# A change to a kernel

A Trainium2 kernel in raw Bass. Each change is traced through the code before it is run; then its result is given, and at the end why.

## The inputs

From the reference program:

~~~python
D_MODEL = 1024
BATCH = 1
SEQ = 512
DEPTH = 1
D_MIX = 2 * D_MODEL
D_POOL = D_MIX // 2
D_MLSTM = D_MIX - D_POOL
POOL_WINDOWS = (2, 4, 8, 16)
N_POOL_GROUPS = len(POOL_WINDOWS)
POOL_GROUP_DIM = D_POOL // N_POOL_GROUPS
N_HEADS = 4
HEAD_DIM = D_MLSTM // N_HEADS
QKV_BLOCK = 4
N_QKV_BLOCKS = D_MLSTM // QKV_BLOCK
CONV_WIDTH = 5
CHUNK = 128
N_DIRS = 2
EPS = 1e-6
NEG_INF = -1e30
DEPTH_2 = 2
N_MIXERS = 2
HEAD_DIM_2 = 64
ROPE_THETA = 10000.0
NORM_EPS = 1e-6
NSA_HEADS = 16
NSA_KV_HEADS = 4
CMP_LEN = 32
CMP_STRIDE = 16
CMP_HIDDEN = 256
SLC_LEN = 64
SLC_TOPK = 16
WIN_LEN = 512
FORCE_BONUS = 1e4
SLC_Q_CHUNK = 16
NSA_IN_DIM = NSA_HEADS * HEAD_DIM_2 + 6 * NSA_KV_HEADS * HEAD_DIM_2 + 3 * NSA_HEADS
SWA_HEADS = 16
SWA_KV_HEADS = 2
SWA_WINDOW = 128
SWA_IN_DIM = SWA_HEADS * HEAD_DIM_2 + 2 * SWA_KV_HEADS * HEAD_DIM_2
Q_BLOCK = 128
D_FF = 2816
CONV_WIDTH_2 = 3
N_A = (DEPTH_2 + 1) // 2
N_B = DEPTH_2 // 2
_drawn_inputs = setup_inputs
def setup_inputs(seed=0):
    out = dict(first_inputs(seed))
    for name, value in second_inputs(seed + 1).items():
        if name != "x":
            out[name + "_2"] = value
    return out
def setup_inputs(seed=0):
    import zlib
    import numpy as np
    out = dict(_drawn_inputs(seed))
    spreads = {}
    factors = {'conv_b': 3.187,
     'nsa_cmp_pe_2': 6.799,
     'nsa_gate_b_2': 3.787,
     'swa_b_qkv_2': 2.982,
     'swa_sinks_2': 59.28,
     'swa_b_o_2': 23.921,
     'ffn_conv_b_2': 3.977,
     'norm_mix_2': 6.056,
     'norm_ffn_2': 2.712,
     'norm_final_2': 7.768}
    for name, (base, spread) in spreads.items():
        noise = np.random.default_rng([zlib.crc32(name.encode()), seed]).standard_normal(out[name].shape)
        drawn = base * np.exp(spread * noise) if base else spread * noise
        out[name] = __import__('jax').numpy.asarray(drawn.astype(out[name].dtype))
    for name, factor in factors.items():
        out[name] = (out[name] * factor).astype(out[name].dtype)
    return out
~~~

## The kernel

This version passes the check below. Parts that the changes do not touch are left out, as marked.

~~~python
from contextlib import ExitStack
import numpy as np
import concourse.bass as bass
from concourse import mybir
F32 = mybir.dt.float32
F32R = mybir.dt.float32r
BF16 = mybir.dt.bfloat16
ALU = mybir.AluOpType
ACT = mybir.ActivationFunctionType
AX = mybir.AxisListType
P = 128
S = 512
NT = S // P
D = 1024
KT = D // P
EPS = 1e-6
HEADS = 4
HD = 256
# ... lines 19 to 23 left out
DH = 64
NG = 4
CMP = 31
CP = 32
# ... lines 28 to 32 left out
SPL = 2
STAGES = [("in", 32), ("wo_pool", 8), ("wo_m", 8), ("nsa", 21), ("nsa_o", 8), ("gu0", 2 * FT),
          ("down0", FT), ("swa", 10), ("swa_o", 8), ("gu1", 2 * FT), ("down1", FT)]
W0, T0, _w, _t = {}, {}, 0, 0
for _name, _n in STAGES:
    W0[_name], T0[_name] = _w, _t
    _w += _n
    _t += 0 if _name.startswith("down") else _n
NW = _w
IN_ORDER = [t for n in range(8) for t in (2 * n, 2 * n + 1, 16 + n)] + list(range(24, 32))
SWA_ORDER = [9, *range(9)]
IN_AT = {t: p for p, t in enumerate(IN_ORDER)}
def stored(w):
# ... lines 46 to 52 stand in the diff
        _ring = [0, 1, 4, 5] if _name == "nsa" and _j < 16 else RING.get(_name, [0, 1])
        BANK.append(_ring[_j % len(_ring)])
        HELD.append(_last.get(BANK[-1], -1))
        _last[BANK[-1]] = len(BANK) - 1
EDGES = ["wo_pool", "wo_m", "nsa_o", "gu0", "swa_o", "gu1"]
LAST_TILE = {"wo_pool": KT - 1, "wo_m": KT - 1, "nsa_o": KT - 1, "gu0": 2 * FT - 1, "swa_o": KT - 1, "gu1": 2 * FT - 1}
GATED = ["nsa", "gu0", "swa", "gu1"]
LEFT = [4, 5, 6, 7, 2, 3, 0, 1]
def x_left(stage, k):
    return (KT - 1) * EDGES.index(stage) + k + 1
def last_in_bank(bank, stage, n):
    return max((T0[stage] + j for j in range(n) if BANK[T0[stage] + j] == bank), default=-1)
XST = [("in", 8), ("wo_pool", 8), ("wo_m", 8), ("nsa", 8), ("gu0", 8), ("down0", FT),
       ("swa", 8), ("gu1", 8), ("down1", FT)]
# ... lines 67 to 70 left out
COLS, _c = {}, 0
for _name, _n in [("g_in", 8), ("g_out", 8), ("pool_scale", 8), ("conv_w", 40), ("conv_b", 8), ("mh", 8),
                  ("skip", 8), ("b_gates", 1), ("g_mix0", 8), ("g_mix1", 8), ("g_ffn0", 8), ("g_ffn1", 8),
                  ("g_fin", 8), ("b_q", 8), ("b_k", 1), ("b_v", 1), ("b_o", 8), ("fcw0", 3 * FT), ("fcw1", 3 * FT),
                  ("fcb0", FT), ("fcb1", FT), ("pe_k", 32), ("pe_v", 32)]:
    COLS[_name] = _c
    _c += _n
# ... lines 78 to 87 stand in the diff
class Steps:
    def __init__(self, eng, sem):
        self.eng, self.sem, self.n, self.off = eng, sem, 0, 0
    def mark(self, ins):
        ins.then_inc(self.sem, 1)
        self.n += 1
        return self.n
    def wait(self, n=None):
        self.eng.wait_ge(self.sem, self.off + (self.n if n is None else n))
def build(nc, a):
    with ExitStack() as ctx:
        def sb(name, shape, dt=F32):
            return ctx.enter_context(nc.sbuf_tensor("sb_" + name, shape, dt))
        def sem(name):
            return ctx.enter_context(nc.semaphore(name))
        R = sb("resid", [P, KT, S])
        XH = sb("x_hi", [P, KT, S], F32R)
        XL = sb("x_lo", [P, KT, S], F32R)
        raw = sb("raw", [P, RAW, KT, P])
        WH = sb("w_hi", [P, SPL, KT, P], F32R)
        WL = sb("w_lo", [P, SPL, KT, P], F32R)
# ... lines 109 to 112 left out
        identb = sb("identb", [P, P], BF16)
        masks = sb("masks", [P, 3, P], BF16)
# ... lines 115 to 117 left out
        PS = ctx.enter_context(nc.psum_tensor("ps", [P, 8, S], F32))
# ... lines 119 to 136 left out
        H = carve(o_u, NT, 1024)
# ... lines 138 to 166 left out
        QN = carve(o + 2048, KT, S)
# ... lines 168 to 218 left out
        tile_split = sem("tile_split")
        tile_used = sem("tile_used")
# ... lines 221 to 255 left out
        s_mm, nmax, p_exp, pt_mm, pt_d, pt_a, w_ready, w_copied, o_mm, o_done, merged = (
            sem(x) for x in ("s_mm", "nmax", "p_exp", "pt_mm", "pt_d", "pt_a", "w_ready", "w_copied",
# ... lines 258 to 264 left out
        def psum(bank, n=S):
            return PS[:, bank, 0:n]
# ... lines 267 to 269 left out
        def _(sp):
# ... lines 271 to 284 left out
            for w in range(RAW, NW):
                if w == RAW:
                    sp.wait_ge(w0_lo, 1)
                else:
                    sp.wait_ge(tile_split, w - RAW)
# ... lines 290 to 295 left out
        def _(pool):
# ... lines 297 to 300 left out
            def attention_out(stage, units, v0, swa):
                pool.wait_ge(tile_used, W0[stage])
# ... lines 303 to 305 left out
                for u in range(groups):
# ... lines 307 to 309 left out
                    pool.wait_ge(o_done, v0 + n * u + 1)
                    if not swa:
                        step.mark(nc.gpsimd.tensor_tensor(t, t, CO[:, c:c + pairs, at], ALU.add))
                        pool.wait_ge(o_done, v0 + 2 * u + 2)
# ... lines 314 to 316 left out
                    for r in range(pairs):
                        step.mark(nc.gpsimd.tensor_copy(XH[:, c + r, at], t[:, r]))
                        step.wait()
                        nc.gpsimd.tensor_tensor(XL[:, c + r, at], t[:, r], XH[:, c + r, at].bitcast(F32), ALU.subtract
                                                ).then_inc(merged, 1)
# ... lines 322 to 326 left out
            for w in range(1, NW):
# ... lines 328 to 331 left out
                for stage in GATED:
                    if w == W0[stage] + 1:
                        pool.wait_ge(xl_ready, X0[stage] + KT)
# ... lines 335 to 339 left out
                nc.gpsimd.tensor_tensor(WL[:, w % SPL], raw[:, w % RAW], WH[:, w % SPL].bitcast(F32), ALU.subtract
                                        ).then_inc(tile_split, 1)
# ... lines 342 to 351 left out
        def _(act):
# ... lines 353 to 359 left out
            def high(w):
# ... lines 361 to 363 left out
                if w >= SPL:
                    act.wait_ge(tile_used, w - SPL + 1)
                nc.scalar.copy(WH[:, w % SPL], raw[:, w % RAW]).then_inc(hi_made, 1)
# ... lines 367 to 374 left out
            def times_gain(ready, gain, behind=None, order=range(KT)):
                for n, k in enumerate(order):
# ... lines 377 to 379 left out
                    nc.scalar.mul(XH[:, k], R[:, k], col(gain, k)).then_inc(xh_ready, 1)
# ... lines 381 to 411 left out
            act.wait_ge(tile_used, W0["wo_pool"])
            for k in range(KT):
                act.wait_ge(yp_ready, k + 1)
                nc.scalar.copy(XH[:, k], SZ[:, k]).then_inc(xh_ready, 1)
            for j in range(KT):
                act.wait_ge(xl_ready, X0["wo_pool"] + j + 1)
# ... lines 418 to 462 left out
            for h in range(HEADS - 1):
# ... lines 464 to 467 left out
                if h == HEADS - 2:
# ... lines 469 to 471 left out
                    for n in range(12):
                        hh = H[:, n % NT, HD * (n // NT):HD * (n // NT + 1)]
                        nc.scalar.activation(hh, hh, ACT.Identity, scale=rv[:, n:n + 1], bias=mb[:, n:n + 1]).then_inc(xhat, 1)
# ... lines 475 to 482 left out
            def gated_high(k):
                if k < KT - 1:
                    act.wait_ge(x_free, x_left("wo_pool", k))
                else:
                    act.wait_ge(tile_used, W0["wo_m"])
                act.wait_ge(*((ym_ready, k + 1) if k < 6 else (yg_ready, k - 5)))
                nc.scalar.copy(XH[:, k], MZ[:, k]).then_inc(xh_ready, 1)
# ... lines 490 to 499 left out
            def two_squares(k):
                act.wait_ge(freed, T0["wo_m"] + k + 1)
# ... lines 502 to 509 left out
            times_gain(lambda k: (freed, T0["wo_m"] + k + 1), "g_mix0", "wo_m")
# ... lines 511 to 520 left out
            def compressed_tokens(tokens):
                for n in tokens:
                    for hh in range(2):
                        half, to = slice(DH * hh, DH * hh + DH), slice(DH * (n % 2), DH * (n % 2) + DH)
                        tok = VC[half].rearrange("p j (c x) -> p j x c", x=CLEN // 2)
                        out = XB[1][to, n // 2].rearrange("p (j h) c -> p h j c", h=2)
                        nc.scalar.activation(out[:, hh, :, 0:CMP], tok[:, :, n % 16, n // 16:n // 16 + CMP], ACT.Identity,
                                             bias=cols[half, COLS["pe_v"] + n:COLS["pe_v"] + n + 1]).then_inc(xv_ready, 1)
            def hidden(kv, n):
                act.wait_ge(hid_mm, n)
                nc.scalar.activation(HID[kv], PS[:, 2 + kv, 0:2 * P].rearrange("p (a b c) -> p a b c", a=2, b=NG),
                                     ACT.Gelu_apprx_tanh).then_inc(hid_ready, 1)
            for j in range(4, 16):
                high(W0["nsa"] + j + 2)
                if j == 4:
                    act.wait_ge(freed, T0["nsa"] + 2)
# ... lines 537 to 571 left out
            high(W0["nsa_o"])
# ... lines 573 to 576 left out
            high(W0["nsa_o"] + 1)
            values_out(2)
            c_tout(2)
            c_out(1)
            values_out(3)
            c_tout(3)
            c_out(2)
            c_out(3)
            def attention(units, v0, swa, last_query=None):
# ... lines 586 to 608 stand in the diff
                def copy_weight(v):
                    c, pairs, m, i = units[v - v0]
                    act.wait_ge(o_mm, v + 1)
                    if v >= 2:
                        act.wait_ge(o_done, v - 1)
                    nc.scalar.copy(WB[:, v % 2, 0:pairs], PS[:, v % 2, 2 * P:2 * P + P * pairs].rearrange("p (r q) -> p r q", q=P)
                                   ).then_inc(w_copied, 1)
                last = v0 + len(units)
                exps(v0)
                for v in range(v0, last):
                    if v + 1 < last:
                        exps(v + 1)
                    if last_query and v == v0:
                        last_query(0)
                    evac(v)
                    if v > v0:
                        copy_weight(v - 1)
                    if last_query and v == v0 + 1:
                        last_query(1)
                copy_weight(last - 1)
            def residual_squares(stage, q):
                done = lambda k: (freed, T0[stage] + k + 1)
                for k in range(KT - 1):
                    high(W0[stage] + k + 2)
                    square(q, k, done)
            def ffn(layer, q):
# ... lines 635 to 643 left out
                def hidden_high(f):
                    act.wait_ge(mid_ready, layer * FT + f + 1)
                    nc.scalar.copy(XH[:, f % 4], MID[:, f]).then_inc(xh_ready, 1)
# ... lines 647 to 656 left out
                for f in range(FT):
# ... lines 658 to 663 left out
                    if f + 4 < FT:
                        act.wait_ge(tile_used, wd + f + 1)
                        hidden_high(f + 4)
            attention(NSA_UNITS, 0, False)
            residual_squares("nsa_o", 3)
            times_gain(lambda k: (freed, T0["nsa_o"] + k + 1), "g_ffn0", "nsa_o")
# ... lines 670 to 682 left out
            def add_bias(j):
                if j == 0:
                    act.wait_ge(freed, T0["swa"] + 1)
                    b, bias = TB[:, 0], col("b_v")
                else:
                    act.wait_ge(q_scaled, j)
                    b, bias = psum(BANK[T0["swa"] + j]), col("b_k") if j == 1 else col("b_q", j - 2)
# ... lines 690 to 707 left out
            attention(SWA_UNITS, len(NSA_UNITS), True, last_query)
            residual_squares("swa_o", 5)
            times_gain(lambda k: (freed, T0["swa_o"] + k + 1), "g_ffn1", "swa_o")
# ... lines 711 to 719 left out
            nc.scalar.activation(tok_std, PS[:, 4:8, 0], ACT.Sqrt, scale=1.0 / D, bias=eps).then_inc(std_ready, 1)
# ... lines 721 to 729 left out
        def _(dve):
            step = Steps(dve, dve_step)
            def split_rest(x, gain, order=range(KT), at=0):
                for n, k in enumerate(order):
                    dve.wait_ge(xh_ready, X0[x] + at + n + 1)
                    nc.vector.scalar_tensor_tensor(XL[:, k], R[:, k], col(gain, k), XH[:, k].bitcast(F32),
# ... lines 736 to 750 left out
            def product(stage, j):
                dve.wait_ge(tile_used, W0[stage] + j + 1)
                return BANK[T0[stage] + j]
            def lo(stage, k, src):
                dve.wait_ge(xh_ready, X0[stage] + k + 1)
                nc.vector.tensor_tensor(XL[:, k], src, XH[:, k].bitcast(F32), ALU.subtract).then_inc(xl_ready, 1)
            def add_residual(stage, bias=None, tiles=range(KT), behind=None):
                for k in tiles:
                    b = product(stage, k)
# ... lines 760 to 769 left out
            nc.vector.tensor_copy(WH[:, 0], raw[:, 0]).then_inc(w0_hi, 1)
            dve.wait_ge(w0_hi, 1)
            nc.vector.tensor_tensor(WL[:, 0], raw[:, 0], WH[:, 0].bitcast(F32), ALU.subtract).then_inc(w0_lo, 1)
# ... lines 773 to 781 left out
            step.mark(nc.vector.memset(U[:, :, US - UPAD:US], 0.0))
            step.wait()
            def set_up(j):
                if j == 1:
                    dve.wait_ge(consts_in, 16 * 13)
                if 1 <= j <= 3:
# ... lines 788 to 794 stand in the diff
                                            ).then_inc(bdt_ready, 1)
                if j == 4:
                    for dst, src in ((identb[:], ident[:]), (masks[:], masks32), (cmask[:], cmask32)):
                        step.mark(nc.vector.tensor_copy(dst, src))
                if j == 5:
                    for p in px:
# ... lines 801 to 836 left out
            def gate_weights():
                step.mark(nc.vector.tensor_tensor(wg, wg, wqkv.rearrange("p n k o -> p (n k o)").unsqueeze(2)
                                                  .broadcast_to([P, 96, 16]), ALU.mult))
                step.wait()
                step.mark(nc.vector.tensor_reduce(wgm[:, :, 0:16], wg.rearrange("p (x o) g -> p x g o", o=4), AX.X, ALU.add))
                step.wait()
                nc.vector.tensor_tensor(wgm[:, 0:8, 0:16], wgm[:, 0:8, 0:16], wgm[:, 8:16, 0:16], ALU.add).then_inc(bd_ready, 1)
            for p, t in enumerate(IN_ORDER[:3 * KT]):
                if t < 8:
                    conv_tile(p, t)
                elif t < 16:
# ... lines 848 to 862 left out
            for j in range(KT):
                lo("wo_pool", j, SZ[:, j])
# ... lines 865 to 871 left out
            step.mark(nc.vector.scalar_tensor_tensor(lf[64:128], PS[64:128, 6, :], 0.0, t[64:128], ALU.min, ALU.subtract))
# ... lines 873 to 876 left out
            nc.vector.tensor_tensor(A[0:64], PS[0:64, 6, :], F[0:64], ALU.subtract).then_inc(a_ready, 1)
# ... lines 878 to 884 left out
            add_residual("wo_pool", tiles=range(2))
            offs = [[0, 512, 896, 1152], [0, 128, 384, 768]]
            def nearest(h):
                for d in range(2):
# ... lines 889 to 891 left out
                    nc.vector.tensor_tensor(WD[:, d], psum(6 + d).rearrange("p (j t) -> p j t", j=NT),
                                            masks[:, d].unsqueeze(1).broadcast_to([P, NT, P]), ALU.add).then_inc(wd_ready, 1)
# ... lines 894 to 943 left out
            add_residual("wo_pool", tiles=range(2, 4))
# ... lines 945 to 958 left out
                    add_residual("wo_pool", tiles=[4 + h])
# ... lines 960 to 966 left out
            for n in range(12, 16):
                hh = H[:, n % NT, HD * (n // NT):HD * (n // NT + 1)]
                nc.vector.tensor_scalar(hh, hh, mv[:, n, 0:1], rv[:, n:n + 1], ALU.subtract, ALU.mult).then_inc(xhat_last, 1)
            add_residual("wo_pool", tiles=[KT - 2])
# ... lines 971 to 981 left out
            add_residual("wo_pool", tiles=[KT - 1])
# ... lines 983 to 1014 left out
            def compressed_tokens(groups):
                pe0 = COLS["pe_k"]
                for g in groups:
                    half = slice(DH * (g % 2), DH * (g % 2) + DH)
# ... lines 1019 to 1043 left out
            def compressed_keys():
                dve.wait_ge(cmp_mm, 1)
                for odd in range(2):
                    q = slice(DH * odd, DH * odd + DH)
                    nc.vector.tensor_copy(BDK[q, :, CP * odd:CP * odd + CP],
                                          PS[q, 2, 2 * P:3 * P].rearrange("p (g o c) -> p g o c", g=2, o=2)[:, :, odd]
                                          ).then_inc(cmp_ready, 1)
            def compressed_values():
                dve.wait_ge(cmp_mm, 2)
                for r in range(4):
                    q = slice(32 * r, 32 * r + 32)
                    nc.vector.tensor_copy(BDV[q, :, r, :], PS[q, 4, 0:2 * P].rearrange("p (g d) -> p g d", g=2)[:, :, 0:DH]
                                          ).then_inc(cmp_ready, 1)
            for n in range(8):
                rotary(psum(product("nsa", 8 + n)), csr, snr, QN[:, n], float(DH) ** -0.5, t0 + 9 + n)
# ... lines 1059 to 1063 left out
            def c_arg(i):
                s_ = PS[:, 2:4, :].rearrange("p a (r c) -> p a r c", c=P)[:, :, :, 0:2 * CP]
# ... lines 1066 to 1069 left out
                for gp in range(2):
                    step.mark(nc.vector.tensor_reduce(cst[:, 0, 8 * gp:8 * gp + 8],
                                                      s_[:, gp].rearrange("p r (o c) -> p r o c", c=CP), AX.X, ALU.max, negate=True))
# ... lines 1073 to 1075 left out
                for gp in range(2):
                    ins = nc.vector.tensor_tensor(
                        SX[i % 2][:, 8 * gp:8 * gp + 8].rearrange("p (r o) c -> p r o c", o=2),
                        s_[:, gp].rearrange("p r (o c) -> p r o c", c=CP),
                        cst[:, 0, 8 * gp:8 * gp + 8].rearrange("p (r o) -> p r o", o=2).unsqueeze(3).broadcast_to([P, 4, 2, CP]),
# ... lines 1081 to 1085 left out
            def c_norm(i):
                dve.wait_ge(cs_exp, i + 1)
                step.mark(nc.vector.tensor_reduce(cst[:, 1], SX[i % 2], AX.X, ALU.add))
# ... lines 1089 to 1097 left out
                nc.vector.tensor_tensor(SX[i % 2], SX[i % 2], cst[:, 2].unsqueeze(2).broadcast_to([P, HQ, CP]), ALU.mult
# ... lines 1099 to 1102 left out
            nc.vector.tensor_copy(HIDR, HID[1].rearrange("p a (g o) c -> p (a g) (o c)", g=2).unsqueeze(2)
                                  .broadcast_to([P, NG, 2, 2 * CP])).then_inc(kv_ready, 1)
# ... lines 1105 to 1111 left out
            nc.vector.tensor_tensor(GT, psum(7).rearrange("p (t x) -> p t x", x=P)[:, :, 0:48],
                                    rows[:, 0:48].unsqueeze(1).broadcast_to([P, NT, 48]), ALU.add).then_inc(gt_raw, 1)
# ... lines 1114 to 1123 left out
            c_norm(3)
            def attention(units, v0, swa, queries=None):
                def maxima(v):
                    c, pairs, m, i = units[v - v0]
                    n = P * pairs * len(key_tiles(i, swa))
                    dve.wait_ge(s_mm, v + 1)
                    b = 2 + 2 * (v % 2)
# ... lines 1131 to 1154 stand in the diff
                    if v >= 2:
                        dve.wait_ge(o_mm, v - 1)
                    if swa:
                        step.mark(nc.vector.tensor_tensor(inv, total, esk[:, v % 4, :, 0:pairs], ALU.add))
                        step.wait()
                        step.mark(nc.vector.reciprocal(inv, inv))
                        step.wait()
# ... lines 1162 to 1169 left out
                def output(v):
                    c, pairs, m, i = units[v - v0]
                    dve.wait_ge(o_mm, v + 1)
                    u = (v - v0) // (1 if swa else 2)
                    if u >= 2:
                        dve.wait_ge(merged, chunks[u - 2])
                    dve.wait_ge(w_copied, v + 1)
                    nc.vector.tensor_tensor(TO[u % 2][m][:, 0:pairs], PS[:, v % 2, 0:P * pairs].rearrange("p (r q) -> p r q", q=P),
                                            WB[:, v % 2, 0:pairs], ALU.mult).then_inc(o_done, 1)
                chunks, done = [], NT * KT if swa else 0
                for c, pairs, m, i in units:
# ... lines 1181 to 1183 left out
                last = v0 + len(units)
                maxima(v0)
                if queries:
                    queries(0)
                maxima(v0 + 1)
                if queries:
                    queries(1)
                evac(v0)
                weight(v0)
                if queries:
                    queries(2)
                for v in range(v0, last):
                    if v + 2 < last:
                        maxima(v + 2)
                    if v + 1 < last:
                        evac(v + 1)
                        weight(v + 1)
                    if v > v0:
                        output(v - 1)
                output(last - 1)
            def ffn(layer):
                st, t0 = f"gu{layer}", T0[f"gu{layer}"]
# ... lines 1206 to 1209 left out
                def rest(f):
                    dve.wait_ge(xh_ready, X0[f"down{layer}"] + f + 1)
                    nc.vector.tensor_tensor(XL[:, f % 4], MID[:, f], XH[:, f % 4].bitcast(F32), ALU.subtract).then_inc(xl_ready, 1)
# ... lines 1213 to 1239 left out
                for n, k in enumerate(LEFT):
                    if n < KT - 1:
                        dve.wait_ge(down_mm, (KT - 1) * layer + n + 1)
                    else:
                        dve.wait_ge(tile_used, W0[f"down{layer}"] + FT)
# ... lines 1245 to 1249 left out
            add_residual("nsa_o", tiles=range(KT - 1), behind=lambda k: k and add_square(3, k))
            split_rest("gu0", "g_ffn0", range(5))
            add_residual("nsa_o", tiles=[KT - 1])
# ... lines 1253 to 1263 left out
            t0 = T0["swa"]
# ... lines 1265 to 1270 left out
            def turned(j):
                dve.wait_ge(qb_ready, j + 1)
                rotary(psum(BANK[t0 + j]), cs, sn, KS[:, 0] if j == 1 else QN[:, j - 2],
# ... lines 1274 to 1286 left out
            attention(SWA_UNITS, len(NSA_UNITS), True, queries)
            add_residual("swa_o", "b_o", tiles=range(KT - 1), behind=lambda k: k and add_square(5, k))
            split_rest("gu1", "g_ffn1", range(5))
            add_residual("swa_o", "b_o", tiles=[KT - 1])
            split_rest("gu1", "g_ffn1", range(5, KT), 5)
# ... lines 1292 to 1306 left out
        def _(pe):
# ... lines 1308 to 1317 left out
            def wait_bank(t):
                if HELD[t] >= 0:
                    pe.wait_ge(freed, HELD[t] + 1)
            def channel_major(stage, j, n):
                w, t = W0[stage] + j, T0[stage] + j
                wait_bank(t)
                pe.wait_ge(*((hi_made, w) if j == 1 and stage in GATED else (tile_split, w)))
                s = w % SPL
                order = LEFT if stage == "swa" else range(KT)
                if j == 0 and stage != "in" and stage not in MERGED:
                    for n_, k in enumerate(order):
                        pe.wait_ge(xh_ready, X0[stage] + n_ + 1)
                        mm(psum(BANK[t]), WH[:, s, k], XH[:, k], start=(n_ == 0), stop=False)
                        mm(psum(BANK[t]), WL[:, s, k], XH[:, k], start=False, stop=False)
                    for n_, k in enumerate(order):
                        pe.wait_ge(xl_ready, X0[stage] + n_ + 1)
                        ins = mm(psum(BANK[t]), WH[:, s, k], XL[:, k], start=False, stop=(n_ == KT - 1))
                    ins.then_inc(tile_used, 1)
                    return
                if j == 1 and stage in GATED:
                    for x in (XH, XL):
                        for k in range(KT):
                            mm(psum(BANK[t]), WH[:, s, k], x[:, k], start=(x is XH and k == 0), stop=False)
                    pe.wait_ge(tile_split, w)
                    for k in range(KT):
                        ins = mm(psum(BANK[t]), WL[:, s, k], XH[:, k], start=False, stop=(k == KT - 1))
# ... lines 1344 to 1352 stand in the diff
                    mm(out, WH[:, s, k], XH[:, k], start=(k == 0), stop=False)
                    mm(out, WH[:, s, k], XL[:, k], start=False, stop=False)
                    ins = mm(out, WL[:, s, k], XH[:, k], start=False, stop=(k == KT - 1))
                    if LAST_TILE.get(stage) == j and k < KT - 1:
                        ins.then_inc(x_free, 1)
                ins.then_inc(tile_used, 1)
            def first_tile():
                pe.wait_ge(w0_hi, 1)
                for k in range(KT):
                    pe.wait_ge(xh_ready, k + 1)
                    mm(psum(BANK[0]), WH[:, 0, k], XH[:, k], start=(k == 0), stop=False)
                    if k == 0:
                        pe.wait_ge(w0_lo, 1)
                    mm(psum(BANK[0]), WL[:, 0, k], XH[:, k], start=False, stop=False)
                    if k >= 1:
                        pe.wait_ge(xl_ready, k)
                        mm(psum(BANK[0]), WH[:, 0, k - 1], XL[:, k - 1], start=False, stop=False)
                pe.wait_ge(xl_ready, KT)
                ins = mm(psum(BANK[0]), WH[:, 0, KT - 1], XL[:, KT - 1], start=False, stop=True)
                ins.then_inc(tile_used, 1)
            def second_tile():
                pe.wait_ge(hi_made, 1)
                for k in range(KT):
                    mm(psum(BANK[1]), WH[:, 1, k], XH[:, k], start=(k == 0), stop=False)
                for k in range(KT):
                    mm(psum(BANK[1]), WH[:, 1, k], XL[:, k], start=False, stop=False)
                pe.wait_ge(tile_split, 1)
# ... lines 1380 to 1387 stand in the diff
                        channel_major(stage, j, n)
                    if j == (2 if stage in ("in", "swa") else 1) and q is not None:
                        two_norms() if q == 2 else norm(q)
                    if stage == "swa" and j == 0:
                        pe.wait_ge(down_added, KT)
                    if stage == "swa" and j == 4:
                        turn_values(10, TB[:, 0], qb_ready, 1, 5)
                    if stage == "nsa" and j in (13, 14):
                        hidden_product(j - 13)
                    if stage == "in" and j in (10, 12):
                        merge_maps(j // 12)
            def hidden_product(kv):
                pe.wait_ge(*((xv_ready, 64) if kv else (xb_ready, 16)))
                pe.wait_ge(consts_in, 16 * 18)
                for ht in range(2):
                    for m in range(16):
                        ins = mm(PS[:, 2 + kv, P * ht:P * (ht + 1)], CW1[kv][:, m, P * ht:P * (ht + 1)],
                                 XB[kv][:, m].rearrange("p g c -> p (g c)"), start=(m == 0), stop=(m == 15))
                ins.then_inc(hid_mm, 1)
            def compressed_values():
                pe.wait_ge(kv_ready, 1)
                pe.wait_ge(freed, T0["nsa"] + 15)
                for gp in range(2):
                    for ht in range(2):
                        ins = mm(PS[:, 4, P * gp:P * (gp + 1)], HIDR[:, 2 * ht + gp].rearrange("p r c -> p (r c)"),
                                 CW2[:, 1, ht], start=(ht == 0), stop=(ht == 1))
                ins.then_inc(cmp_mm, 1)
            def turn_values(n, src, ready, value, bank_free):
# ... lines 1416 to 1418 left out
                for i in range(NT):
                    ins = nc.tensor.transpose(PS[:, 7, P * i:P * (i + 1)], src[:, P * i:P * (i + 1)], ident[:])
# ... lines 1421 to 1429 left out
            def merge_maps(n):
# ... lines 1431 to 1433 left out
                for j in range(4 * n, 4 * n + 4):
                    ins = mm(PS[:, 7, P * (j % 4):P * (j % 4) + P], BDT[1][:, j], BDT[0][:, j], start=True, stop=True)
                ins.then_inc(qk_mm, 1)
            linear("in", 32, 0)
# ... lines 1438 to 1450 left out
            for j in range(KT):
# ... lines 1452 to 1459 left out
                for i in range(NT):
                    ins = mm(PS[:, 5, P * i:P * (i + 1)], U[:, j, UPAD + P * i:UPAD + P * (i + 1)],
                             BD[2][:, j].rearrange("p a b -> p (a b)"), start=True, stop=True)
                ins.then_inc(vt_mm, 1)
                if j % 2 == 1:
                    for q in range(4):
                        n = j - 1 + q // 2
                        ins = mm(PS[32 * q:32 * q + 32, 7, :], wgm[:, 16 * (q % 2) + n], U[:, n, UPAD:UPAD + S] if q % 2 else C[:, n],
# ... lines 1468 to 1491 left out
            def numerators(h):
# ... lines 1493 to 1496 left out
                for i in range(NT):
# ... lines 1498 to 1500 left out
                    for d in range(2):
                        if i == 0:
                            pe.wait_ge(freed, T0["wo_pool"] + (3 + d if h == 0 else min(4 + h, 6)))
# ... lines 1504 to 1523 left out
            pe.wait_ge(freed, T0["wo_pool"] + 2)
            for n, src in ((0, gr[3]), (1, gr[5])):
                for i in range(NT):
                    ins = nc.tensor.transpose(PS[:, 1, 64 * (4 * n + i):64 * (4 * n + i) + 64], src[0:64, P * i:P * (i + 1)],
                                              ident[0:64, 0:64])
            ins.then_inc(cols_mm, 1)
            channel_major("wo_pool", 2, KT)
            pe.wait_ge(acol_ready, 1)
            channel_major("wo_pool", 3, KT)
            for h in range(HEADS - 1):
# ... lines 1534 to 1536 left out
                if h < HEADS - 2:
                    pe.wait_ge(fwd_out, NT * (h + 1))
                    pe.wait_ge(bwd_out, NT * (h + 1))
                    channel_major("wo_pool", 4 + h, KT)
# ... lines 1541 to 1545 left out
            channel_major("wo_pool", KT - 2, KT)
            for j in range(2, 6):
                turn_head(j)
            channel_major("wo_pool", KT - 1, KT)
# ... lines 1550 to 1552 left out
            linear("wo_m")
            linear("nsa", 16, 2)
            pe.wait_ge(hid_ready, 1)
            for ht in range(2):
                ins = mm(PS[:, 2, 2 * P:3 * P], CW2[:, 0, ht], HID[0][:, ht].rearrange("p g c -> p (g c)"), start=(ht == 0), stop=(ht == 1))
            ins.then_inc(cmp_mm, 1)
            channel_major("nsa", 16, 21)
            compressed_values()
            def c_scores(i):
                if i == 0:
                    pe.wait_ge(freed, T0["nsa"] + 16)
# ... lines 1564 to 1566 left out
                for gp in range(2):
                    mm(psum(2 + gp).rearrange("p (r c) -> p r c", c=P), identb[:],
                       cmask[:, i].unsqueeze(1).broadcast_to([P, 4, P]), start=True, stop=False)
                    for r in range(4):
                        ins = mm(PS[:, 2 + gp, P * r:P * (r + 1)], QN[:, 4 * gp + r, P * i:P * (i + 1)], BDK[:, gp],
                                 start=False, stop=(r == 3))
                ins.then_inc(cs_mm, 1)
            def c_turn(i):
# ... lines 1575 to 1577 left out
                for n in range(4):
                    ins = nc.tensor.transpose(PS[:, 6, P * n:P * (n + 1)],
                                              SX[i % 2][:, 4 * n:4 * n + 4].rearrange("p r c -> p (r c)"), ident[:])
                ins.then_inc(cs_t, 1)
            def c_out(i):
                pe.wait_ge(cs_tout, i + 1)
                pe.wait_ge(cmp_ready, 6)
                for c in range(KT):
# ... lines 1586 to 1588 left out
                    ins = mm(PS[:, 4 + gp, P * r:P * (r + 1)], BDV[:, gp, 2 * (c % 2):2 * (c % 2) + 2].rearrange("p r d -> p (r d)"),
# ... lines 1590 to 1592 left out
            t0 = T0["nsa"]
            c_scores(0)
            channel_major("nsa", 17, 21)
            turn_values(0, TS, freed, t0 + 17, 0)
            c_scores(1)
            channel_major("nsa", 18, 21)
# ... lines 1599 to 1602 left out
            channel_major("nsa", 19, 21)
# ... lines 1604 to 1607 left out
            channel_major("nsa", 20, 21)
            turn_values(3, TM, freed, t0 + 20, 3)
            c_out(1)
            c_turn(2)
            turn_values(4, TS, freed, t0 + 21, 4)
            c_out(2)
            c_turn(3)
            def last_chunk():
                c_out(3)
# ... lines 1617 to 1655 stand in the diff
                    pe.wait_ge(pt_a, v + 1)
                    if v >= 2:
                        pe.wait_ge(o_done, v - 1)
                    pe.wait_ge(w_ready, v + 1)
                    for r in range(pairs):
                        nc.tensor.transpose(PS[:, v % 2, P * (2 + r):P * (3 + r)], WN[:, v % 2, r], ident[:])
                    js = key_tiles(i, swa)
                    V = (VS, VW)[m]
                    for n, j in enumerate(js):
                        for hh in range(2):
                            g = hh if swa else 2 * (c // 4) + hh
                            pt = PT_[:, v % 2, hh, 0:P * pairs * len(js)].rearrange("p (r j q) -> p j r q", r=pairs, q=P)
                            ins = mm(PS[DH * hh:DH * hh + DH, v % 2, 0:P * pairs].rearrange("p (r q) -> p r q", q=P), V[:, j, g],
                                     pt[:, n], start=(n == 0), stop=(n == len(js) - 1))
                    ins.then_inc(o_mm, 1)
                last = v0 + len(units)
                score(v0)
                if lead:
                    lead()
                score(v0 + 1)
                if last_tile:
                    last_tile()
                    pe.wait_ge(freed, T0["swa"] + 8)
                    pe.wait_ge(tok_out, 5)
                turn(v0)
# ... lines 1681 to 1691 stand in the diff
                wd, xd = W0[sd], X0[sd]
                linear(st, 2 * FT, q)
                order = sorted(range(KT), key=lambda k: last_in_bank(k, st, 2 * FT))
                for f in range(FT):
                    s, x = (wd + f) % SPL, f % 4
                    pe.wait_ge(tile_split, wd + f)
                    pe.wait_ge(xh_ready, xd + f + 1)
                    if f == 0:
                        for k in order:
                            if last_in_bank(k, st, 2 * FT) >= 0:
                                pe.wait_ge(freed, last_in_bank(k, st, 2 * FT) + 1)
                            mm(psum(k), WH[:, s, k], XH[:, x], start=True, stop=False)
                            mm(psum(k), WL[:, s, k], XH[:, x], start=False, stop=False)
                        pe.wait_ge(xl_ready, xd + 1)
                        for k in order:
                            ins = mm(psum(k), WH[:, s, k], XL[:, x], start=False, stop=False)
                        ins.then_inc(tile_used, 1)
                        continue
                    pe.wait_ge(xl_ready, xd + f + 1)
                    for n, k in enumerate(LEFT if f == FT - 1 else range(KT)):
                        mm(psum(k), WH[:, s, k], XH[:, x], start=False, stop=False)
                        mm(psum(k), WH[:, s, k], XL[:, x], start=False, stop=False)
                        ins = mm(psum(k), WL[:, s, k], XH[:, x], start=False, stop=(f == FT - 1))
                        if f == FT - 1 and n < KT - 1:
# ... lines 1716 to 1730 stand in the diff
                pe.wait_ge(*((sq_pairs, n + 1) if n < 2 else (sq_acc, 7 * 6 + 3)))
                for i in range(NT):
                    ins = mm(PS[:, 4 + i, 0:1], squares[:, P * i:P * (i + 1)], ones[:, 0:1], start=(n == 0), stop=(n == 2))
            ins.then_inc(sq_sum, 1)
            pe.wait_ge(rstd_ready, 7)
            pe.wait_ge(down_added, 2 * KT)
            for bank in (2, 3):
                for i in range(NT):
                    ins = nc.tensor.transpose(PS[:, bank, P * i:P * (i + 1)], tok_rstd[:, i:i + 1].broadcast_to([P, P]), ident[:])
# ... lines 1740 to 1747 left out
def _constants():
    r, c = np.arange(P)[:, None], np.arange(P)[None, :]
    low = np.float32(-1e30)
    masks = np.stack([np.where(m, np.float32(0), low) for m in (c >= r, c <= r, c > r)], 1)
    pos = np.arange(S)
    end = np.arange(CP) * 16 + CLEN - 1
    cm = np.where((end[None, :] <= pos[:, None]) & (np.arange(CP)[None, :] < CMP), np.float32(0), low)
# ... lines 1755 to 1770 left out
    return {
        "ident": np.eye(P, dtype=np.float32),
        "masks": masks, "cmask": cmask,
        "invc": np.ascontiguousarray(np.broadcast_to(invc, (P, 4, S))),
# ... lines 1775 to 1777 left out
def _layout(i):
# ... lines 1779 to 1781 left out
    head_nsa = [(2 * (c // 4) + hh) * 4 + c % 4 for c in range(8) for hh in range(2)]
    head_swa = [hh * 8 + c for c in range(8) for hh in range(2)]
# ... lines 1784 to 1793 left out
    swa = np.concatenate([sw[:, HQ * DH:HQ * DH + P][:, k2], sw[:, :HQ * DH][:, rot(head_swa)], sw[:, HQ * DH + P:]], 1)
# ... lines 1795 to 1846 left out
~~~

## The check

Each version is built for the chip and then run in the instruction-level simulator with its race detector on. The run must end, and the outputs must be finite and agree with the reference within bounds. A version can fail by a data race, a semaphore race, a deadlock, NaN or inf, wrong values, a read of memory that it has not written, or a refusal by the build. The simulator fills memory that was never written with NaN and refuses most reads of bytes that still belong to an earlier tile. The race detector takes semaphore waits and drains, with what follows from them, as order. Queue order serves between TensorE's matmuls and transposes, except in the row-tile case below; on another engine it does not order a compute instruction's write after an earlier compute instruction's read, whatever the distance. It also counts as data races, when nothing orders them, two engines on one PSUM bank and 32-partition quadrant, reads included; two matmuls from different row tiles of one tiling mode into one bank and quadrant; and two Pool instructions in which different Q7 cores both read or both write the same 16 partitions, the cores being counted from each operand's start partition. A wait on an engine's compute instruction covers its earlier compute instructions. Most reads of SBUF or PSUM bytes last written under another tensor's name are refused, padding included.

## Change 1, to the kernel above

~~~diff
--- before.py
+++ after.py
@@ -46,7 +46,7 @@
     if 0 <= w - W0["swa"] < len(SWA_ORDER):
         return W0["swa"] + SWA_ORDER[w - W0["swa"]]
     return IN_ORDER[w] if w < len(IN_ORDER) else w
-RING = {"wo_pool": [0, 1, 0, 1, 0, 1, 2, 3], "in": [0, 1, 2, 3, 4, 5, 6], "gu0": [0, 1, 2, 3, 4, 5], "gu1": [0, 1, 2, 3, 4, 5], "swa": [4, 5, 2, 3, 0, 1, 4, 6, 0, 1]}
+RING = {"nsa_o": [2, 3, 0, 1], "swa_o": [2, 3, 0, 1], "wo_pool": [0, 1, 0, 1, 0, 1, 2, 3], "in": [0, 1, 2, 3, 4, 5, 6], "gu0": [0, 1, 2, 3, 4, 5], "gu1": [0, 1, 2, 3, 4, 5], "swa": [4, 5, 2, 3, 0, 1, 4, 6, 0, 1]}
 BANK, HELD, _last = [], [], {}
 for _name, _n in STAGES:
     for _j in range(0 if _name.startswith("down") else _n):
@@ -78,10 +78,13 @@
 NCOL = _c
 NROW = 64
 MERGED = {"nsa_o": 3 * KT, "swa_o": NT * KT + 3 * KT}
+MERGED_PARTS = {"nsa_o": (6, 7), "swa_o": (4, 6)}
 TURNED = [6, 7, 4, 5, 0, 1, 6, 7]
 NSA_UNITS = [(c, 1 if i >= 2 else 2, m, i) for i in range(NT) for c in range(0, 8, 1 if i >= 2 else 2) for m in range(2)]
 SWA_UNITS = ([(c, 2, 0, i) for i in range(2) for c in range(0, 6, 2)] + [(6, 2, 0, i) for i in range(2)]
              + [(c, 2, 0, i) for i in range(2, NT) for c in range(0, 8, 2)])
+def maxima_done(v):
+    return 2 * v + 2 if v < len(NSA_UNITS) else len(NSA_UNITS) + v + 1
 def key_tiles(i, swa):
     return range(max(i - 1, 0), i + 1) if swa else range(i + 1)
 OUT_DVE = 6
@@ -586,23 +589,23 @@
                 def exps(v):
                     c, pairs, m, i = units[v - v0]
                     n = P * len(key_tiles(i, swa))
-                    act.wait_ge(nmax, v + 1)
                     if v >= 2:
-                        act.wait_ge(pt_mm, v - 1)
+                        act.wait_ge(pt_mm, 2 * (v - 1))
                     if swa:
                         act.wait_ge(qb_raw, v - v0 + 1)
                         nc.scalar.activation(esk[:, v % 4], ske[:, v % 4], ACT.Exp)
                     for hh in range(2):
+                        act.wait_ge(nmax, maxima_done(v) if swa else 2 * v + hh + 1)
                         for r in range(pairs):
                             ins = nc.scalar.activation(PE_[:, v % 2, hh, n * r:n * (r + 1)],
                                                        PS[:, 2 + 2 * (v % 2) + hh, n * r:n * (r + 1)], ACT.Exp,
                                                        bias=nmr[:, v % 4, hh, r:r + 1],
                                                        accum_out=sums[:, v % 4, hh, r:r + 1])
-                    ins.then_inc(p_exp, 1)
+                        ins.then_inc(p_exp, 1)
                 def evac(v):
                     c, pairs, m, i = units[v - v0]
                     n = P * pairs * len(key_tiles(i, swa))
-                    act.wait_ge(pt_mm, v + 1)
+                    act.wait_ge(pt_mm, 2 * v + 2)
                     if v >= 2:
                         act.wait_ge(o_mm, v - 1)
                     nc.scalar.copy(PT_[:, v % 2, 1, 0:n], psum(7, n)).then_inc(pt_a, 1)
@@ -788,7 +791,7 @@
                     nc.vector.tensor_tensor(
                         BD[j - 1], wqkv[:, j - 1].unsqueeze(2).broadcast_to([P, KT, 32, 4]),
                         bdm.unsqueeze(1).unsqueeze(3).broadcast_to([P, KT, 32, 4]), ALU.mult).then_inc(bd_ready, 1)
-                if j == 4:
+                if j == 3:
                     dve.wait_ge(bd_ready, 2)
                     for n in range(2):
                         nc.vector.transpose(BDT[n].rearrange("p k c -> p (k c)"), BD[n].rearrange("p k a b -> p (k a b)")
@@ -1131,24 +1134,25 @@
                     s_ = PS[:, b:b + 2, 0:n].rearrange("p h (r n) -> p h r n", r=pairs)
                     low = nmr[:, v % 4, :, 0:pairs]
                     if not swa:
-                        nc.vector.tensor_reduce(low, s_, AX.X, ALU.max, negate=True).then_inc(nmax, 1)
+                        for hh in range(2):
+                            nc.vector.tensor_reduce(low[:, hh], s_[:, hh], AX.X, ALU.max, negate=True).then_inc(nmax, 1)
                         return
                     sink = nsk.rearrange("p (a b) -> p a b", a=2)[:, :, c:c + pairs]
                     step.mark(nc.vector.tensor_reduce(nmx[:, v % 4, :, 0:pairs], s_, AX.X, ALU.max, negate=True))
                     step.wait()
                     nc.vector.tensor_tensor(low, nmx[:, v % 4, :, 0:pairs], sink, ALU.min).then_inc(nmax, 1)
-                    dve.wait_ge(nmax, v + 1)
+                    dve.wait_ge(nmax, maxima_done(v))
                     nc.vector.tensor_tensor(ske[:, v % 4, :, 0:pairs], low, sink, ALU.subtract).then_inc(qb_raw, 1)
                 def evac(v):
                     c, pairs, m, i = units[v - v0]
                     n = P * pairs * len(key_tiles(i, swa))
-                    dve.wait_ge(pt_mm, v + 1)
+                    dve.wait_ge(pt_mm, 2 * v + 1)
                     if v >= 2:
                         dve.wait_ge(o_mm, v - 1)
                     nc.vector.tensor_copy(PT_[:, v % 2, 0, 0:n], psum(6, n)).then_inc(pt_d, 1)
                 def weight(v):
                     c, pairs, m, i = units[v - v0]
-                    dve.wait_ge(p_exp, v + 1)
+                    dve.wait_ge(p_exp, 2 * v + 2)
                     total, inv = sums[:, v % 4, :, 0:pairs], tot[:, :, 0:pairs]
                     out = WN[:, v % 2, 0:pairs].rearrange("p r (h d) -> p h r d", d=DH)
                     spread = lambda x: x.unsqueeze(3).broadcast_to([P, 2, pairs, DH])
@@ -1344,9 +1348,7 @@
                     ins.then_inc(tile_used, 1)
                     return
                 for k in range(KT):
-                    if j == 0 and stage in MERGED:
-                        pe.wait_ge(merged, MERGED[stage] + k + 1)
-                    elif j == 0:
+                    if j == 0:
                         pe.wait_ge(xh_ready, X0[stage] + k + 1)
                         pe.wait_ge(xl_ready, X0[stage] + k + 1)
                     out = psum(BANK[t])
@@ -1380,8 +1382,20 @@
                 for k in range(KT):
                     ins = mm(psum(BANK[1]), WL[:, 1, k], XH[:, k], start=False, stop=(k == KT - 1))
                 ins.then_inc(tile_used, 1)
-            def linear(stage, n=KT, q=None):
-                for j in range(n):
+            def merged_part(stage, j, ks):
+                w, t = W0[stage] + j, T0[stage] + j
+                if ks[0] == 0:
+                    wait_bank(t)
+                    pe.wait_ge(tile_split, w)
+                for k in ks:
+                    pe.wait_ge(merged, MERGED[stage] + k + 1)
+                    mm(psum(BANK[t]), WH[:, w % SPL, k], XH[:, k], start=(k == 0), stop=False)
+                    mm(psum(BANK[t]), WH[:, w % SPL, k], XL[:, k], start=False, stop=False)
+                    ins = mm(psum(BANK[t]), WL[:, w % SPL, k], XH[:, k], start=False, stop=(k == KT - 1))
+                if ks[-1] == KT - 1:
+                    ins.then_inc(tile_used, 1)
+            def linear(stage, n=KT, q=None, first=0):
+                for j in range(first, n):
                     if stage == "in" and j < 2:
                         second_tile() if j else first_tile()
                     else:
@@ -1617,39 +1631,39 @@
                 pe.wait_ge(tok_out, 4)
                 pe.wait_ge(cs_out, 8)
                 pe.wait_ge(freed, T0["nsa_o"])
-            def attention(units, v0, swa, lead=None, last_tile=None):
+            def attention(stage, units, v0, swa, lead=None, last_tile=None):
                 def score(v):
                     c, pairs, m, i = units[v - v0]
                     js = key_tiles(i, swa)
                     n, k0 = P * len(js), P * js[0]
                     K = KS[:, 0] if swa else (KS, KW)[m][:, c // 4]
                     if v - v0 >= 2 or v >= 2 and not swa:
-                        pe.wait_ge(p_exp, v - 1)
+                        pe.wait_ge(p_exp, 2 * (v - 1))
                     if swa:
                         pe.wait_ge(freed, T0["swa"] + 2 + c + pairs)
                     if swa and v == v0 + 1:
                         pe.wait_ge(freed, T0["swa"] + 7)
+                    s_ = [PS[:, 2 + 2 * (v % 2) + hh, 0:n * pairs].rearrange("p (r n) -> p r n", r=pairs) for hh in range(2)]
                     for r in range(pairs):
-                        s_ = [PS[:, 2 + 2 * (v % 2) + hh, n * r:n * (r + 1)] for hh in range(2)]
                         for hh in range(2):
                             half = slice(DH * hh, DH * hh + DH)
-                            mm(s_[hh], QN[half, c + r, P * i:P * (i + 1)], K[half, k0:k0 + n], start=True, stop=False)
-                        for hh in range(2):
-                            if swa and i >= 1:
-                                mm(s_[hh][:, 0:P], identb[:], masks[:, 2], start=False, stop=False)
-                            ins = mm(s_[hh][:, n - P:n], identb[:], masks[:, 1], start=False, stop=True)
+                            mm(s_[hh][:, r], QN[half, c + r, P * i:P * (i + 1)], K[half, k0:k0 + n], start=(r == 0), stop=False)
+                    masked = lambda x: masks[:, x].unsqueeze(1).broadcast_to([P, pairs, P])
+                    for hh in range(2):
+                        if swa and i >= 1:
+                            mm(s_[hh][:, :, 0:P], identb[:], masked(2), start=False, stop=False)
+                        ins = mm(s_[hh][:, :, n - P:n], identb[:], masked(1), start=False, stop=True)
                     ins.then_inc(s_mm, 1)
                 def turn(v):
                     c, pairs, m, i = units[v - v0]
-                    pe.wait_ge(p_exp, v + 1)
-                    if v >= 1:
-                        pe.wait_ge(pt_d, v)
-                        pe.wait_ge(pt_a, v)
                     for hh in range(2):
+                        pe.wait_ge(p_exp, 2 * v + hh + 1)
+                        if v >= 1:
+                            pe.wait_ge(pt_a if hh else pt_d, v)
                         for n in range(pairs * len(key_tiles(i, swa))):
                             ins = nc.tensor.transpose(PS[:, 6 + hh, P * n:P * (n + 1)], PE_[:, v % 2, hh, P * n:P * (n + 1)],
                                                       ident[:])
-                    ins.then_inc(pt_mm, 1)
+                        ins.then_inc(pt_mm, 1)
                 def output(v):
                     c, pairs, m, i = units[v - v0]
                     pe.wait_ge(pt_d, v + 1)
@@ -1681,11 +1695,19 @@
                 for v in range(v0, last):
                     if v + 2 < last:
                         score(v + 2)
+                    if v + 2 == last:
+                        pe.wait_ge(p_exp, 2 * (last - 1))
+                        merged_part(stage, 0, range(MERGED_PARTS[stage][0]))
                     if v + 1 < last:
                         turn(v + 1)
                     if last_tile and v < v0 + 2:
                         pe.wait_ge(freed, T0["swa"] + 9 + v - v0)
                     output(v)
+                early, most = MERGED_PARTS[stage]
+                merged_part(stage, 0, range(early, most))
+                merged_part(stage, 1, range(most))
+                merged_part(stage, 0, range(most, KT))
+                merged_part(stage, 1, range(most, KT))
             def ffn(layer, q):
                 st, sd = f"gu{layer}", f"down{layer}"
                 w0, t0, x0 = W0[st], T0[st], X0[st]
@@ -1716,15 +1738,15 @@
                             ins.then_inc(down_mm, 1)
                     ins.then_inc(tile_used, 1)
             pe.wait_ge(cs_arg, NT)
-            attention(NSA_UNITS, 0, False, last_chunk)
+            attention("nsa_o", NSA_UNITS, 0, False, last_chunk)
             pe.wait_ge(o_done, len(NSA_UNITS))
-            linear("nsa_o")
+            linear("nsa_o", first=2)
             ffn(0, 3)
             pe.wait_ge(down_added, 1)
             linear("swa", 9, 4)
-            attention(SWA_UNITS, len(NSA_UNITS), True, None, lambda: channel_major("swa", 9, 10))
+            attention("swa_o", SWA_UNITS, len(NSA_UNITS), True, None, lambda: channel_major("swa", 9, 10))
             pe.wait_ge(o_done, len(NSA_UNITS) + len(SWA_UNITS))
-            linear("swa_o")
+            linear("swa_o", first=2)
             ffn(1, 5)
             pe.wait_ge(down_added, KT + 4)
             for n, squares in enumerate((SQ6[0], SQ6[2], RMS)):
~~~

### Trace

1. The hunks in order.
   - `RING`: `nsa_o` and `swa_o` tiles now cycle banks 2, 3, 0, 1.
   - `MERGED_PARTS` gives (6, 7) and (4, 6). `maxima_done` gives thresholds for `nmax`.
   - ACT `exps` and `evac`: `nmax` waited per half, `p_exp` raised twice per unit, `pt_mm` thresholds doubled.
   - `set_up`: the BDT transposes move from j == 4 to j == 3.
   - DVE `maxima`: two reduces per NSA unit. `evac` waits `2 * v + 1`, `weight` waits `2 * v + 2`.
   - PE `channel_major` drops its `MERGED` branch. `merged_part` is new, and `linear` gains `first`.
   - PE `score`: one mask matmul per half and key edge. `turn` waits and signals per half.
   - PE loop: `merged_part` calls inside and after attention. Callers pass a stage and use `first=2`.

2. Unit counts. NSA has 8+8+16+16 = 48 units, v 0..47. SWA has 6+2+4+4 = 16 units, v 48..63. The i = 3 SWA units are v = 60 (c 0), 61 (c 2), 62 (c 4) and 63 (c 6).

3. `nmax`. Do the two formulas meet? NSA v=0 gives 1, 2 and v=47 gives 95, 96. The first SWA unit raises it to 97, and `maxima_done(48)` = 48+48+1 = 97. v=63 gives 112 = 96+16. They agree.

4. `p_exp` and `pt_mm`.
   - `exps(v)` waits `pt_mm` 2(v-1), which is the second half of `turn(v-2)`. For v=2 that is 2, the end of `turn(0)`, so PE_ slot v%2 has been read.
   - `score(v)` waits `p_exp` 2(v-1), the end of `exps(v-2)`. That followed both maxima of v-2, so banks 2+2(v%2) and the next have no reader left.
   - `weight(v)` waits 2v+2, both halves.
   - `turn(v)` half 0 writes bank 6 after `pt_d` v, and half 1 writes bank 7 after `pt_a` v. DVE reads only bank 6 and ACT only bank 7, so starting DVE's copy at 2v+1 while bank 7 is being written is no bank conflict.

5. Could ACT's half 0 meet DVE's second reduce? ACT reads bank 2+2(v%2) and DVE reads the next bank. The operands fit as well: `low[:, hh]` is [P, pairs] and `s_[:, hh]` is [P, pairs, n].

6. `score` accumulation. The first matmul (r == 0) starts the bank and clears its written bits. The r = 1 matmul has `start=False` on disjoint columns whose bits are clear, so it overwrites, as the Trainium skill's PSUM page describes. The masks then accumulate. In the SWA i >= 1 case, mask 2 lands on the first 128 keys of each r and mask 1 on the last 128. The sums are the same as before.

7. BDT at j == 3. BD[0] and BD[1] have raised `bd_ready` to 2 at j = 1, 2, and BD[2]'s increment follows on the same engine. `dve.wait_ge(bd_ready, 2)` covers the two sources read.

8. Banks of the merged tiles. Tile 0 takes bank 2 and tile 1 takes bank 3. At v+2 == last the wait is `p_exp` 2(last-1): 94 for NSA, the end of `exps(46)`, and 126 for SWA, the end of `exps(62)`. Both units are even and use banks 2 and 3, so those banks are free. Tiles 2 and 3 take banks 0 and 1 after the `o_done` wait of the caller. `tile_used` is raised for tile 0 before tile 1. The calls of `attention_out` relative to Pool's splits are left out, so `tile_split` for these weights cannot be settled here.

9. Question: do the `merged` waits placed inside the PE loop need work that stands behind them? NSA first. At PE v=46, `merged_part` 0 with k 0..5 waits up to `merged` 24+6 = 30. k=5 comes from units 42 and 43.
   - DVE's `output(43)` is in its iteration v=44, after `maxima(46)`, `evac(45)` and `weight(45)`.
   - Those need `score(46)` (PE v=44) and `turn(45)` (PE v=44), both already issued.
   - ACT's `copy_weight(43)` stands after `exps(45)` and `evac(44)`, which need `turn(44)` at most.
   
   On the printed attention lines, the NSA placement can proceed.

10. SWA at PE v=62: 62+2 == 64, so `merged_part(stage, 0, range(4))` runs before `turn(63)`. Its thresholds are 32+24+k+1 = 57, 58, 59, 60.
    - NSA supplies 32 increments. Each SWA unit supplies 2 (`for r in range(pairs)`). Units 48..60 are 13, giving 32+26 = 58.
    - The wait for 59 (k=2) therefore needs unit 61 (c = 2) merged.
    - Pool waits `o_done` v0 + n·u + 1 with n=1 and u=13, i.e. 62, which is DVE's `output(61)`.

11. Where does DVE issue `output(61)`? Its loop calls `output(v - 1)` last, so this is iteration v=62. That iteration first runs `evac(v + 1)` = `evac(63)`, with `dve.wait_ge(pt_mm, 2 * v + 1)` = 127. Earlier turns 0..62 give 126 increments. The 127th comes from the first half of `turn(63)`.

12. PE issues `turn(63)` in iteration v=62 by `if v + 1 < last: turn(v + 1)`, directly after `merged_part`. So PE waits for `merged` 59, Pool for `o_done` 62, DVE for `pt_mm` 127, and only PE's next lines raise `pt_mm` to 127.
    - Could another increment close the gap? `pt_mm` is raised only in `turn`. `o_done` is raised only in DVE's `output`, whose earlier iteration v=61 runs `output(60)`, leaving 61.
    - Even if Pool waited differently, column block c = 2 for i = 3 is produced by `output(61)` alone.
    
    The cycle closes on every schedule.

13. Remaining places. After the loop, the parts (4, 6), tile 1 over 0..5 and the tails come after every `turn` and `output`, so their order is sound. In `channel_major` the removed branch carried only the `merged` waits for j == 0. Tile 0 now goes through `merged_part`, which has them, and tiles 2..7 follow in PE order. `gu0` and `gu1` banks take HELD values computed from the new ring.

14. Weighing. The per-half semaphore counts, the bank choice and the NSA interleaving hold on the printed lines. The SWA value 4 in `MERGED_PARTS` asks for two column blocks more than DVE can have delivered before `turn(63)`. That is a certain circular wait between TensorE, Pool and VectorE, and no earlier fault appeared in the printed lines. The forecast is a deadlock in the second attention's last units.

Verdict before the run: it deadlocks (chance of passing: 3 in 100).

### Result

The version deadlocked.

~~~text
DeadlockException: Deadlock detected!
simulate(): machine quiescent with 29 timeline(s) still parked — deadlock:
  core 0 I-1203: parked on SemWait { wait: SyncWait { sync_type: semaphore, id: 213, ant_name: Some("o_done"), wait_mode: sem_ge_imm, wait_value: Some(62), wait_reg: None }, receive_overhead_ns: 35 }
  core 0 I-13444: parked on SemWait { wait: SyncWait { sync_type: semaphore, id: 214, ant_name: Some("merged"), wait_mode: sem_ge_imm, wait_value: Some(59), wait_reg: None }, receive_overhead_ns: 29 }
[cut]
~~~

## Trying a fix

Steps 10 to 12 found it: `merged` 59 is TensorE's wait for k = 2, and `o_done` 62 Pool's for unit 61; VectorE's `pt_mm` wait is in the cut. `(4, 6)` is at fault. Only k = 0 and 1 may precede `turn(63)`; `(6, 7)` for `nsa_o` can stay.

~~~diff
--- before.py
+++ after.py
@@ -79,5 +79,5 @@
 NROW = 64
 MERGED = {"nsa_o": 3 * KT, "swa_o": NT * KT + 3 * KT}
-MERGED_PARTS = {"nsa_o": (6, 7), "swa_o": (4, 6)}
+MERGED_PARTS = {"nsa_o": (6, 7), "swa_o": (2, 6)}
 TURNED = [6, 7, 4, 5, 0, 1, 6, 7]
 NSA_UNITS = [(c, 1 if i >= 2 else 2, m, i) for i in range(NT) for c in range(0, 8, 1 if i >= 2 else 2) for m in range(2)]
~~~

The early part now ends at `merged` 58, which `output(60)` supplies in VectorE's iteration 61, needing nothing past `turn(62)`. TensorE had already passed 57 and 58 in the failing run. Columns 2 to 5 follow `turn(63)` and `output(63)`, when units 61 and 62 can be delivered. Tile 1's `tile_split` and the left-out lines of the last feed-forward are the risk; the first attention used the same order and got through. Chance of passing: 88 in 100.

The patched version passed the check.

The run confirms that `(2, 6)` ends the hang and that the linear and feed-forward parts behind it complete; the patched version was not run on a chip. The patch cures the circular wait. Blocks k = 2 and 3, which change 1 placed ahead of `turn(63)`, now stand behind it. `(6, 7)` needs no mending. The other hunks ran only together, so none is proven alone.

## Why change 1 failed

The deciding rule comes from the code: a wait must not stand in a queue before the instruction on which its increment depends. Before the change, `swa_o`'s `merged` waits stood in `channel_major`, called by `linear` after the whole attention loop and the caller's `o_done` wait, behind every `turn`. A chip would hang too: the Trainium skill's page on debugging hangs lists an unsatisfiable set of semaphore waits among the usual causes.

The trace in hindsight. The forecast was right, and steps 10 to 12 decided it; their counts hold on a recount.

Step 10 used "with n=1" for Pool's wait although the line that sets `n` is left out; the parked value agrees, since 48 + 13 + 1 = 62. Step 8 left the `tile_split` order open. TensorE passed that wait for tile 0 before it parked, and the patched version passes with tile 1 as well, so the doubt is settled. The same pass agrees with step 9 for NSA, whose `(6, 7)` is unchanged, and with steps 3 to 7 and 13, though it tests none of them alone.

To carry over. When a wait on another engine is moved to an earlier place in its queue, work out which unit supplies its threshold, and follow what the producers wait for first, engine by engine. None of that may stand later on the waiting engine's own queue; check each caller apart, since units here supply blocks at different rates.
